# A change to a kernel

A Trainium2 kernel in raw Bass. Each change is traced through the code before it is run; then its result is given, and at the end why.

## The inputs

From the reference program:

~~~python
D_MODEL = 1024
BATCH = 1
SEQ = 512
DEPTH = 1
CHUNK = 64
RWKV_HEADS = 16
RWKV_HEAD_DIM = 64
RWKV_DIM = RWKV_HEADS * RWKV_HEAD_DIM
DECAY_LORA = 64
ICL_LORA = 64
GATE_LORA = 128
RWKV_COLS = 3 * RWKV_DIM + DECAY_LORA + ICL_LORA + GATE_LORA
RWKV_SPLITS = (RWKV_DIM, 2 * RWKV_DIM, 3 * RWKV_DIM, 3 * RWKV_DIM + DECAY_LORA, 3 * RWKV_DIM + DECAY_LORA + ICL_LORA)
GN_EPS = 64e-5
ATT_HQ = 16
ATT_HKV = 4
ATT_GROUP = ATT_HQ // ATT_HKV
ATT_DH = 64
WINDOW = 128
WINDOW_CHUNKS = WINDOW // CHUNK
Q_COLS = ATT_HQ * ATT_DH
KV_COLS = ATT_HKV * ATT_DH
QKV_COLS = Q_COLS + 2 * KV_COLS
N_BRANCH = 2
GATE_COLS = N_BRANCH * D_MODEL
IN_COLS = RWKV_COLS + QKV_COLS + GATE_COLS
D_FF = 2816
CONV_WIDTH = 3
RMS_EPS = 1e-6
NEG_INF = -1e30
kernel_name = 'hybrid_rwkv7_swa_sink_convffn'
_drawn_inputs = setup_inputs
def setup_inputs(seed: int = 0) -> dict:
    key = jax.random.key(seed)
    ks = jax.random.split(key, 32)
    f32 = jnp.float32
    L = DEPTH
    def nrm(k, shape, scale):
        return jax.random.normal(k, shape, f32) * scale
    return {
        'x': nrm(ks[0], (BATCH, SEQ, D_MODEL), 1.0),
        'norm1_g': 1.0 + nrm(ks[1], (L, D_MODEL), 0.05),
        'w_in': nrm(ks[2], (L, D_MODEL, IN_COLS), D_MODEL ** -0.5),
        'rwkv_mu': jax.random.uniform(ks[3], (L, RWKV_COLS), f32),
        'w0': jax.random.uniform(ks[4], (L, RWKV_DIM), f32, -6.0, 0.0),
        'w2': nrm(ks[5], (L, DECAY_LORA, RWKV_DIM), 0.1),
        'a0': nrm(ks[6], (L, RWKV_DIM), 0.5),
        'a2': nrm(ks[7], (L, ICL_LORA, RWKV_DIM), ICL_LORA ** -0.5),
        'g2': nrm(ks[8], (L, GATE_LORA, RWKV_DIM), GATE_LORA ** -0.5),
        'k_k': 0.85 + nrm(ks[9], (L, RWKV_DIM), 0.05),
        'k_a': 1.0 + nrm(ks[10], (L, RWKV_DIM), 0.05),
        'r_k': nrm(ks[11], (L, RWKV_HEADS, RWKV_HEAD_DIM), 0.1),
        'lnx_w': 1.0 + nrm(ks[12], (L, RWKV_DIM), 0.05),
        'lnx_b': nrm(ks[13], (L, RWKV_DIM), 0.02),
        'b_qkv': nrm(ks[14], (L, QKV_COLS), 0.02),
        'attn_sink': nrm(ks[15], (L, ATT_HQ), 1.0),
        'gate_b': nrm(ks[16], (L, GATE_COLS), 0.1),
        'w_proj_a': nrm(ks[17], (L, RWKV_DIM, D_MODEL), RWKV_DIM ** -0.5),
        'w_proj_b': nrm(ks[18], (L, Q_COLS, D_MODEL), Q_COLS ** -0.5),
        'w_out': nrm(ks[19], (L, D_MODEL, D_MODEL), D_MODEL ** -0.5),
        'norm2_g': 1.0 + nrm(ks[20], (L, D_MODEL), 0.05),
        'w_up': nrm(ks[21], (L, D_MODEL, 2 * D_FF), D_MODEL ** -0.5),
        'conv_w': nrm(ks[22], (L, CONV_WIDTH, 2 * D_FF), CONV_WIDTH ** -0.5),
        'conv_b': nrm(ks[23], (L, 2 * D_FF), 0.02),
        'w_down': nrm(ks[24], (L, D_FF, D_MODEL), D_FF ** -0.5),
        'normf_g': 1.0 + nrm(ks[25], (D_MODEL,), 0.05),
    }
def setup_inputs(seed=0):
    import zlib
    import numpy as np
    out = dict(_drawn_inputs(seed))
    spreads = {}
    factors = {'w2': 4.484,
     'k_k': 4.216,
     'k_a': 3.26,
     'lnx_w': 3.757,
     'lnx_b': 8.0,
     'b_qkv': 4.393,
     'attn_sink': 8.0,
     'gate_b': 4.425,
     'conv_b': 4.033}
    for name, (base, spread) in spreads.items():
        noise = np.random.default_rng([zlib.crc32(name.encode()), seed]).standard_normal(out[name].shape)
        drawn = base * np.exp(spread * noise) if base else spread * noise
        out[name] = __import__('jax').numpy.asarray(drawn.astype(out[name].dtype))
    for name, factor in factors.items():
        out[name] = (out[name] * factor).astype(out[name].dtype)
    return out
~~~

## The kernel

This version passes the check below. Parts that the changes do not touch are left out, as marked.

~~~python
from contextlib import ExitStack, contextmanager
import numpy as np
import concourse.bass as bass
from concourse import mybir
F32 = mybir.dt.float32
F32R = mybir.dt.float32r
F16 = mybir.dt.float16
U32 = mybir.dt.uint32
ALU = mybir.AluOpType
ACT = mybir.ActivationFunctionType
AX = mybir.AxisListType.X
P = 128
T = 512
D = 1024
KT = D // P
NT = T // P
C = 128
HD = 64
PAIRS = 8
DFF = 2816
FT = DFF // P
RW = 3328
QKV = 1536
AC = 64
# ... lines 25 to 28 left out
RAW, HL = 4, 2
N_AUX, N_QKV, N_RKV, N_GATE, N_PROJ, N_OUT, N_UP = 0, 2, 14, 38, 54, 70, 78
N_DOWN = N_UP + 2 * FT
N_END = N_DOWN + 3 * KT
DOWN_K = (8, 8, FT - 16)
PARAMS, N_PAR = {}, 0
# ... lines 35 to 37 left out
    PARAMS[_name] = (N_PAR, _n)
    N_PAR += _n
PAR_ROWS = (126, 88, 88)
class Chain:
    def __init__(self, eng, sem):
        self.eng, self.sem, self.base, self.k = eng, sem, 0, 0
    def __call__(self, ins):
        self.k += 1
        ins.then_inc(self.sem, 1)
# ... lines 47 to 55 left out
def build(nc, x, norm1_g, w_in, rwkv_mu, w0, w2, a0, a2, g2, k_k, k_a, r_k, lnx_w, lnx_b,
          b_qkv, attn_sink, gate_b, w_proj_a, w_proj_b, w_out, norm2_g, w_up, conv_w,
          conv_b, w_down, normf_g, out):
    with ExitStack() as ctx:
        def sb(name, shape, dt=F32):
            return ctx.enter_context(nc.sbuf_tensor(name, shape, dt))
        def sem(name):
            return ctx.enter_context(nc.semaphore(name))
        ident = sb("ident", [P, P])
# ... lines 65 to 78 left out
        eps_col = sb("eps_col", [P, 2])
        sink = sb("sink", [P, 8])
        lora = sb("lora", [P, D])
        g2s = sb("g2s", [P, D])
        lora_w_in = sb("lora_w_in", [P, T])
        lora_a_in = sb("lora_a_in", [P, T])
        lora_g_in = sb("lora_g_in", [P, T])
        raw = sb("raw", [P, RAW, KT, P])
        whi = sb("whi", [P, HL, KT, P], F32R)
# ... lines 88 to 93 stand in the diff
        K = 1024
        def size(shape, dt):
            return (int(np.prod(shape[1:])) * (2 if dt == F16 else 4) + 31) // 32 * 32
        def at(off, name, shape, dt=F32):
            assert off + size(shape, dt) <= arena_bytes, name
            return nc.alloc_sbuf_tensor_at(name, shape, dt, offset=base + off)
        def taker(off, end):
            place = [off]
            def take(name, shape, dt=F32):
                t = at(place[0], name, shape, dt)
                place[0] += size(shape, dt)
                assert place[0] <= end, name
                return t
            return take
        XHL, ZR, QR, KVR = 0, 32 * K, 80 * K, 96 * K
# ... lines 109 to 117 left out
        rows = at(QR + 4 * K, "rows", [P, 3, P])
        mixed = at(WR, "mixed", [P, 2, T])
        gst = at(WR + 4 * K, "gst", [P, 2, T])
        take = taker(WR + 8 * K, arena_bytes)
# ... lines 122 to 131 left out
        take = taker(KVR, arena_bytes)
# ... lines 133 to 145 left out
        take = taker(XHL, ZR)
# ... lines 147 to 159 left out
        up = take("up", [P, 4, HD])
        zp = take("zp", [P, 4, HD])
        state = take("state", [P, P])
        stm = take("stm", [P, P])
        lorap = take("lorap", [P, P])
# ... lines 165 to 171 stand in the diff
        yal = at(XHL + 16 * K, "yal", [P, KT, T], F32R)
        ybh = at(ZR + 16 * K, "ybh", [P, KT, T], F32R)
        ybl = at(ZR + 32 * K, "ybl", [P, KT, T], F32R)
        mh = at(ZR, "mh", [P, KT, T], F32R)
        ml = at(QR, "ml", [P, KT, T], F32R)
        gl = at(KVR, "gl", [P, 2, 2, T])
        gs = at(KVR + 28 * K + 8 * K, "gs", [P, 2, 2, T])
        ta = at(KVR + 8 * K, "ta", [P, 2, T])
        xblk = at(KVR + 12 * K, "xblk", [P, 2, NT, P])
        hh = at(ZR, "hh", [P, FT, T], F32R)
        hl = at(ZR + 2 * K * FT, "hl", [P, FT, T], F32R)
        X1 = ZR + 4 * K * FT
# ... lines 184 to 195 stand in the diff
        w_hi = sem("w_hi")
        w_lo = sem("w_lo")
        slot_done = sem("slot_done")
        ps_free = sem("ps_free")
# ... lines 200 to 204 left out
        rows_in = sem("rows_in")
# ... lines 206 to 232 left out
        pair_done = sem("pair_done")
# ... lines 234 to 284 left out
        yh_ready = sem("yh_ready")
        yl_ready = sem("yl_ready")
# ... lines 287 to 298 left out
        silu_ready = sem("silu_ready")
        h_ready = sem("h_ready")
        hh_ready = sem("hh_ready")
# ... lines 302 to 310 stand in the diff
        w_down_v = w_down[0].rearrange("(k p) c -> p k c", p=P)
        w_out_v = w_out[0].rearrange("(k p) c -> p k c", p=P)
        w_pa_v = w_proj_a[0].rearrange("(k p) c -> p k c", p=P)
        w_pb_v = w_proj_b[0].rearrange("(h k p) c -> h p k c", h=2, p=HD)
        w_q_v = w_in[0, :, RW:RW + D].rearrange("(k p) (h t c) -> h p k t c", p=P, h=2, c=HD)
        w_k_v = w_in[0, :, RW + D:RW + QKV].rearrange("(k p) (b h t c) -> b h p k t c", p=P, b=2,
                                                      h=2, c=HD)
        x_v = x[0].rearrange("(j p) c -> p j c", p=P)
        out_v = out[0].rearrange("(j p) c -> p j c", p=P)
        def flat(ap):
            return ap.rearrange("p a b -> p (a b)")
# ... lines 322 to 325 left out
        def _(sp):
            def load(n, b, pieces, reuse=True):
                if reuse:
                    sp.wait_ge(w_lo, n - 3)
                for dst, src in pieces:
                    sp.dma_start(dst, src).then_inc(loaded[b], 16)
            def by_k(b, src, kn=KT):
                h = kn // 2
                return [(raw[:, b, 0:h, :], src[:, 0:h]), (raw[:, b, h:kn, :], src[:, h:kn])]
            def by_col(b, lo, hi):
                return [(raw[:, b, :, 0:HD], lo), (raw[:, b, :, HD:P], hi)]
            for j in range(NT):
# ... lines 338 to 343 stand in the diff
                     reuse=n >= RAW)
            for u in range(4):
                b = (2 + u) % RAW
                kv, g = divmod(u, 2)
                load(N_QKV + 8 + u, b, by_col(b, w_k_v[kv][0][:, :, g, :], w_k_v[kv][1][:, :, g, :]))
            with sp.Fori(0, 6) as i:
                for u in range(4):
                    b = (2 + u) % RAW
# ... lines 352 to 357 left out
            with sp.Fori(0, 4) as i:
                for u in range(4):
                    b = (2 + u) % RAW
                    cols = bass.ts(i * 2 + u // 2, P)
# ... lines 362 to 371 left out
            with sp.Fori(0, FT // 2) as i:
                for u in range(4):
                    b = (2 + u) % RAW
                    src = w_up_v[:, :, (u % 2) * DFF:][:, :, bass.ts(i * 2 + u // 2, P)]
                    load(i * 4 + N_UP + u, b, by_k(b, src))
            with sp.Fori(0, 2) as i:
                for u in range(12):
                    b = (2 + u) % RAW
                    m, s = divmod(u, 3)
                    src = w_down_v[:, 8 * s:8 * s + DOWN_K[s], bass.ts(i * 4 + m, P)]
                    load(i * 12 + N_DOWN + u, b, by_k(b, src, DOWN_K[s]))
# ... lines 383 to 389 stand in the diff
        def _(pool):
            chain = Chain(pool, pool_chain)
# ... lines 392 to 396 left out
            diagonal(ident, 1.0)
            pool.wait_ge(pool_chain, chain.k)
            pool.memset(eps_col[:, 0:1], 1e-6).then_inc(consts, 1)
# ... lines 400 to 434 left out
            pool.memset(kc[HD:P, :, 0, :], 0.0).then_inc(consts, 1)
            pool.dma_start(lora[0:HD, :], w2[0]).then_inc(misc_in, 16)
            pool.dma_start(lora[HD:P, :], a2[0]).then_inc(misc_in, 16)
            pool.dma_start(g2s[:, :], g2[0]).then_inc(misc_in, 16)
            sv = attn_sink[0].rearrange("(half g ii b) -> b g ii half", half=2, g=2, ii=2)
            for b in range(2):
                for u in range(4):
                    g, ii = divmod(u, 2)
                    src = sv[b][g][ii:ii + 1].to_broadcast([HD, 2])
# ... lines 444 to 447 left out
            def gate_out(i, u):
                pool.wait_ge(ps_free, i * 2 + N_GATE + u + 1)
# ... lines 450 to 466 left out
            def to_chunk_end(n):
                k_p = z[:, bass.ds(n + 8, 1), :].rearrange("p a t -> p (a t)")
                pool.wait_ge(kmod_ready, n + 1)
                pool.tensor_tensor(k_p, z[:, bass.ds(n, 1), :].rearrange("p a t -> p (a t)"),
                                   kmod[:, :], ALU.mult).then_inc(rk_product, 1)
# ... lines 472 to 513 left out
            pool.wait_ge(pair_done, PAIRS)
# ... lines 515 to 530 left out
            pool.dma_start(gf[:, :], normf_g.rearrange("(o n) -> o n", o=1).to_broadcast([P, D]))\
                .then_inc(gf_in, 16)
            pool.wait_ge(gf_in, 16)
        @block.scalar
        def _(act):
            chain = Chain(act, act_chain)
            def split(n, b, hb, first=False):
                act.wait_ge(loaded[b], load_values(n, b))
# ... lines 539 to 544 stand in the diff
                              ("lb", lnx_b[0]), ("bg", gate_b[0])):
# ... lines 546 to 566 stand in the diff
                chain(act.activation(junk[:, :], xt[:, j, :], ACT.Square,
                                     accum_out=stat[:, j:j + 1]))
            act.activation(stat[:, 4:8], stat[:, 0:4], ACT.Sqrt, scale=1.0 / D,
                           bias=eps_col[:, 0:1]).then_inc(x_sq, 1)
            act.wait_ge(par_t, 1)
            act.activation(par[:, :], ps[7][:, 0:N_PAR], ACT.Copy).then_inc(par_ready, 1)
            act.wait_ge(par_ready, 1)
            split(0, 0, 0, first=True)
            split(1, 1, 1, first=True)
            for k in range(KT):
                act.wait_ge(x_t, k + 1)
                act.activation(xh[:, k, :], ps[2 + k % 4][:, :], ACT.Copy,
                               scale=col["g1"][:, k:k + 1]).then_inc(xh_ready, 1)
            def keep(dst, n, bank, mt):
                act.wait_ge(slot_done, n + 1)
                act.activation(dst, ps[bank][:, :], ACT.Copy, scale=omu[:, mt:mt + 1] if
                               isinstance(mt, int) else omu[:, bass.ds(mt, 1)]).then_inc(half_read, 1)
# ... lines 584 to 589 left out
            act.wait_ge(ps_free, 2)
# ... lines 591 to 593 left out
            def biased(dst, n, bank, func, bias):
                act.wait_ge(slot_done, n + 1)
                act.activation(dst, ps[bank][:, :], func, bias=bias).then_inc(ps_free, 1)
            oq = PARAMS["bq"][0]
            act.wait_ge(ps_free, N_QKV)
# ... lines 599 to 609 left out
            def window(c):
                act.activation(qc[:, :, :], q[:, :, bass.ds(c * AC, AC)], ACT.Copy,
                               scale=HD ** -0.5)
# ... lines 613 to 618 left out
            def values_back(c):
                act.wait_ge(vtok_ps, c + 1)
                act.activation(vtok[:, :, 0:4:3, :],
                               ps[4][:, 0:2 * P].rearrange("p (g h v) -> p g h v", g=2, h=2),
                               ACT.Copy).then_inc(vtok_ready, 1)
            def exponentials(c):
                act.wait_ge(sc_ready, c + 1)
                for u in range(8):
                    act.activation(sc[:, u, :], sc[:, u, :], ACT.Exp, bias=nmx[:, u:u + 1],
                                   accum_out=den[:, u:u + 1])
# ... lines 629 to 633 left out
            act.wait_ge(ps_free, N_RKV)
# ... lines 635 to 644 left out
            with act.Fori(1, 6) as i:
                for u in range(4):
                    rkv(i, u)
            act.wait_ge(ps_free, N_GATE)
            def attend(i, c, w, follow=2):
                def gate_tile(u):
                    n = i * 4 + N_GATE + 2 * w + u
# ... lines 652 to 657 stand in the diff
                        .then_inc(pt_ready, 1)
                if follow > 0:
                    exponentials(c + 1)
                split(i * 4 + N_GATE + 2 * w + 2, 2 * w, 0)
                gate_tile(0)
                if follow > 1:
                    window(c + 2)
                if follow > 0:
# ... lines 666 to 676 left out
            def key_square(n):
                act.activation(vfix[:, :], z[:, bass.ds(n + 16, 1), :], ACT.Copy)
                act.activation(t2[:, :], z[:, bass.ds(n + 8, 1), :], ACT.Square,
                               scale=pcol("kk", n)).then_inc(sq_ready, 1)
            def key_norm(n):
                act.wait_ge(ss_ps, n + 1)
                act.activation(knorm[:, :], ps[6][:, 0:2 * NT], ACT.Sqrt).then_inc(norm_ready, 1)
# ... lines 684 to 691 stand in the diff
                               bias=whalf[:, bass.ds(n, 1)]).then_inc(tanh_ready, 1)
            def rate_tanh(n):
                act.wait_ge(lora_ps, n * 2 + 2)
                act.activation(t1[:, :], ps[7][:, :], ACT.Tanh, scale=0.5,
                               bias=ahalf[:, bass.ds(n, 1)]).then_inc(tanh_ready, 1)
            def exponentials_of(n, par2):
# ... lines 698 to 703 left out
                act.activation(ei[:, :], t0[:, :], ACT.Exp, scale=-1.0).then_inc(exps_ready, 1)
                table(ACT.Sqrt)
            def norm_head(d):
                act.wait_ge(out_ps, d + 1)
                act.activation(ysb[:, :], ps[6][:, :], ACT.Copy).then_inc(y_copied, 1)
            def norm_square(d):
                act.wait_ge(yc_ready, d + 1)
                act.activation(ysq[:, :], ysb[:, :], ACT.Square).then_inc(ysq_ready, 1)
# ... lines 712 to 715 left out
            def copies(n, d):
# ... lines 717 to 719 left out
                act.activation(n1[:, :, :, :], gb[:, :, :, 0:C], ACT.Copy).then_inc(n1_ready, 1)
# ... lines 721 to 723 left out
                act.activation(flat(btok), ps[0][:, :], ACT.Copy).then_inc(tok_ready, 1)
                act.activation(flat(ktok), ps[1][:, :], ACT.Copy).then_inc(tok_ready, 1)
            def group(t, g):
                return t[:, 2 * g:2 * g + 2].rearrange("p j h t -> p (j h t)")
            def invert(n, par2, d, following=True):
                for lv in range(LEVELS):
# ... lines 730 to 738 left out
                    if lv == 3:
                        act.wait_ge(rk_product, n + 1)
                        act.activation(z[:, bass.ds(n + 8, 1), :], z[:, bass.ds(n + 8, 1), :],
                                       ACT.Copy, scale=pcol("rk", n)).then_inc(rk_ready, 1)
# ... lines 743 to 746 left out
                for g in range(2):
                    act.wait_ge(r_ps, n * 2 + g + 1)
                    act.activation(v1[:, 2 * g:2 * g + 2].rearrange("p j h t -> p (j h t)"),
                                   ps[2 * g][:, :], ACT.Copy).then_inc(r_ready, 1)
# ... lines 751 to 768 left out
            key_square(1)
            invert(0, 0, None)
            with act.Fori(0, 3) as i:
# ... lines 772 to 785 stand in the diff
                    if u % 2 == 0:
                        act.wait_ge(gate_in[u // 2], i * 32 + 32)
                        act.activation(flat(gs[:, u // 2]), flat(gl[:, u // 2]), ACT.Sigmoid)\
                            .then_inc(gate_ready, 1)
                    split(n + 2, u % RAW, u % 2)
                    if u % 2:
                        act.wait_ge(mix_ready, m + 1)
                        act.activation(mh[:, bass.ds(m, 1), :], ta[:, u // 2, :], ACT.Copy)\
                            .then_inc(mh_ready, 1)
            with act.Fori(0, 2) as i:
                for u in range(4):
                    n, m = i * 4 + N_OUT + u, i * 4 + u
                    split(n + 2, u % RAW, u % 2)
                    act.wait_ge(slot_done, n + 1)
# ... lines 800 to 805 stand in the diff
            for k in range(KT):
                act.wait_ge(xs_ready, k + 1)
                act.activation(xnh[:, k, :], sq1[:, k % 2, :], ACT.Copy,
                               scale=col["gn2"][:, k:k + 1]).then_inc(xnh_ready, 1)
            with act.Fori(0, FT // 2) as i:
                for u in range(4):
# ... lines 812 to 815 left out
                    act.activation(c[:, :], ps[u % 2][:, :], ACT.Identity,
                                   scale=par[:, bass.ds(j + (PARAMS["cw2"][0] + half), 1)],
                                   bias=par[:, bass.ds(j + (PARAMS["cb"][0] + half), 1)])\
                        .then_inc(half_read, 1)
                    if u % 2 == 0:
                        act.wait_ge(ps_free, n + 1)
                        act.activation(cg[:, :], cg[:, :], ACT.Silu).then_inc(silu_ready, 1)
                    else:
# ... lines 824 to 842 stand in the diff
            def split(n, b, hb):
                dve.wait_ge(w_hi, n + 1)
                dve.tensor_tensor(flat(wlo[:, hb]), flat(raw[:, b]), flat(whi[:, hb]).bitcast(F32),
                                  ALU.subtract).then_inc(w_lo, 1)
            def lo_part(dst, src, hi, s, k):
                dve.tensor_tensor(dst, src, hi.bitcast(F32), ALU.subtract).then_inc(s, k)
# ... lines 849 to 866 left out
            def shift(dst, n, bank, mt):
                dve.wait_ge(half_read, n + 1 if isinstance(n, int) and n < 2 else n - (N_RKV - 2) + 1)
                dve.scalar_tensor_tensor(dst[:, 1:T], ps[bank][:, 0:T - 1],
                                         par[:, bass.ds(mt + om, 1)], dst[:, 1:T], ALU.mult,
                                         ALU.add).then_inc(ps_free, 1)
# ... lines 872 to 878 left out
            def maxima(c):
                mask = notfirst[:, bass.ds(c * AC, P)].unsqueeze(1).to_broadcast([P, 4, P])
                dve.wait_ge(scores_ps, c + 1)
                for g in range(2):
                    last = dve.tensor_tensor(sc[:, 4 * g:4 * g + 4, :],
# ... lines 884 to 898 left out
            def rkv(i, u):
                n, m = i * 4 + N_RKV + u, i * 4 + u
                split(n + 2, u % RAW, u % 2)
                dst = z[:, m:m + 1, :] if isinstance(m, int) else z[:, bass.ds(m, 1), :]
                shift(dst.rearrange("p a t -> p (a t)"), n, u % 2, m)
            dve.wait_ge(ps_free, N_RKV)
# ... lines 905 to 1025 left out
            def invert(n, d, following=True):
                for lv in range(LEVELS):
# ... lines 1028 to 1033 left out
                    for g in range(2):
                        yg = yy[:, 2 * g:2 * g + 2].rearrange("p j h t -> p (j h) t")
                        dve.wait_ge(y_ps, n * (2 * LEVELS) + (2 * lv + g + 1))
                        dve.tensor_tensor(yg, ps[2 * g][:, :].rearrange("p (u t) -> p u t", t=C),
                                          yg if lv else
                                          ident16[:, :].unsqueeze(1).to_broadcast([P, 4, C]),
                                          ALU.add).then_inc(y_ready, 1)
# ... lines 1041 to 1048 left out
                for g in range(2):
                    dve.wait_ge(n_ps, n * 2 + g + 1)
                    dve.tensor_tensor(xf[:, 2 * g:2 * g + 2].rearrange("p j h t -> p (j h t)"),
                                      ps[2 * g][:, :],
                                      xx[:, 2 * g:2 * g + 2].rearrange("p j h t -> p (j h t)"),
                                      ALU.add).then_inc(xf_ready, 1)
            def scan(d, par2, pieces):
                pieces = list(pieces)
                def fill():
                    if pieces:
                        pieces.pop(0)()
                dve.memset(state[:, :], 0.0)
                dve.memset(stm[:, :], 0.0).then_inc(s_ready, 1)
                for j in range(NT):
                    dve.wait_ge(z_ps, d * NT + j + 1)
                    dve.tensor_copy(zp[:, 0:4:3, :],
                                    ps[4 + j % 2][:, 0:P].rearrange("p (h v) -> p h v", h=2))\
                        .then_inc(z_ready, 1)
                    fill()
                    dve.wait_ge(u_ps, d * NT + j + 1)
                    dve.tensor_copy(up[:, 0:4:3, :],
                                    ps[5 - j % 2][:, 0:P].rearrange("p (h v) -> p h v", h=2))\
                        .then_inc(u_ready, 1)
                    fill()
                    if j < NT - 1:
                        dve.wait_ge(s_ps, d * (NT - 1) + j + 1)
                        chain(dve.scalar_tensor_tensor(state[:, :], state[:, :],
                                                       dtot[:, par2, j:j + 1],
                                                       ps[4 + j % 2][:, 0:P], ALU.mult, ALU.add))
                        dve.scalar_tensor_tensor(stm[:, :], state[:, :], em[:, par2, j + 1:j + 2],
                                                 headones[:, :], ALU.mult, ALU.mult)\
                            .then_inc(s_ready, 1)
                        fill()
                for piece in pieces:
                    piece()
# ... lines 1084 to 1098 left out
            value_tokens(0)
            invert(0, None)
            with chain.loop(3, 2 * CHAINED) as i:
# ... lines 1102 to 1119 stand in the diff
                    split(n + 2, u % RAW, u % 2)
                    dve.wait_ge(slot_done, n + 1)
                    if u % 2 == 0:
                        dve.wait_ge(gate_ready, m + 1)
                        dve.tensor_tensor(ta[:, u // 2, :], ps[0][:, :], gs[:, u // 2, 0, :],
                                          ALU.mult).then_inc(ps_free, 1)
                    else:
                        dve.tensor_tensor(gs[:, u // 2, 1, :], ps[1][:, :], gs[:, u // 2, 1, :],
                                          ALU.mult).then_inc(ps_free, 1)
                        dve.wait_ge(ps_free, n + 1)
                        dve.tensor_tensor(ta[:, u // 2, :], ta[:, u // 2, :], gs[:, u // 2, 1, :],
                                          ALU.add).then_inc(mix_ready, 1)
# ... lines 1132 to 1135 left out
            with dve.Fori(0, 2) as i:
                for u in range(4):
                    n, m = i * 4 + N_OUT + u, i * 4 + u
                    split(n + 2, u % RAW, u % 2)
                    dve.wait_ge(ps_free, n + 1)
# ... lines 1141 to 1158 left out
            with chain.loop(FT // 2, 4) as i:
                for u in range(4):
# ... lines 1161 to 1168 left out
                    dve.scalar_tensor_tensor(
                        c[:, 2:T], ps[u % 2][:, 0:T - 2],
                        par[:, bass.ds(j + (PARAMS["cw0"][0] + half), 1)], c[:, 2:T],
                        ALU.mult, ALU.add).then_inc(ps_free, 1)
                    if u % 2:
                        dve.wait_ge(ps_free, n + 1)
                        dve.wait_ge(silu_ready, j + 1)
                        dve.tensor_tensor(cv[:, :], cv[:, :], cg[:, :], ALU.mult)\
                            .then_inc(h_ready, 1)
                        dve.wait_ge(hh_ready, j + 1)
# ... lines 1179 to 1203 stand in the diff
                        before_last=None, ready=None):
                pe.wait_ge(w_lo, n + 1)
                if first and tile_n is not None:
                    pe.wait_ge(ps_free, tile_n - 1)
                for k in range(kn):
# ... lines 1209 to 1215 left out
                    ins = pe.matmul(ps[bank][:, :], wlo[:, hb, k, :], hi(k), start=False,
                                    stop=last and k == kn - 1)
                ins.then_inc(slot_done, 1)
            pe.wait_ge(consts, 1)
            pe.wait_ge(rows_in, 16 * 21)
            o = 0
            for i, n in enumerate(PAR_ROWS):
                ins = pe.transpose(ps[7][:, o:o + n], rows[0:n, i, :], ident[0:n, 0:n])
                o += n
            ins.then_inc(par_t, 1)
            pe.wait_ge(x_scaled, NT)
            for k in range(KT):
                if k >= 4:
                    pe.wait_ge(xl_ready, k - 3)
                for j in range(NT):
                    ins = pe.transpose(ps[2 + k % 4][:, j * P:(j + 1) * P],
                                       xt[:, j, k * P:(k + 1) * P], ident[:, :])
                ins.then_inc(x_t, 1)
# ... lines 1234 to 1245 left out
            def attention_scores(c):
                pe.wait_ge(win_in, c + 1)
                for g in range(2):
                    for ii in range(2):
                        t = 4 * g + 2 * ii
                        ins = pe.matmul(ps[2 + g][:, ii * 2 * P:(ii + 1) * 2 * P],
                                        flat(qc[:, t:t + 2, :]), flat(kc[:, g, :, :]),
                                        start=True, stop=True)
                ins.then_inc(scores_ps, 1)
            def values(c):
                pe.wait_ge(vwin_in, c + 1)
                for g in range(2):
                    ins = pe.transpose(ps[4][:, g * P:(g + 1) * P], vc[:, g, :], ident[:, :])
                ins.then_inc(vtok_ps, 1)
# ... lines 1260 to 1264 left out
            def attend(i, c, w, last=False):
                n = i * 4 + N_GATE + 2 * w
                pe.wait_ge(probs_ready, c + 1)
                for u in range(8):
                    ins = pe.transpose(ps[5 + u // 4][:, (u % 4) * P:(u % 4 + 1) * P],
# ... lines 1270 to 1356 left out
            def invert(n, d, following=True):
# ... lines 1358 to 1420 left out
                for g in range(2):
                    pe.wait_ge(r_ready, n * 2 + g + 1)
                    for u in range(4):
                        j, h = 2 * g + u // 2, u % 2
                        ins = pe.matmul(ps[2 * g][:, u * C:(u + 1) * C], v1[:, j, h, :],
                                        xx[:, j, h, :], start=True, stop=True)
                    ins.then_inc(n_ps, 1)
            def scan(d, par2):
                pe.wait_ge(s_ready, d * NT + 1)
                for j in range(NT):
                    v_h = [flat(vp[:, j, 2 * h:2 * h + 2, :]) for h in range(2)]
                    z_h = [flat(zp[:, 2 * h:2 * h + 2, :]) for h in range(2)]
                    u_h = [flat(up[:, 2 * h:2 * h + 2, :]) for h in range(2)]
                    zb, ub, yb = ps[4 + j % 2][:, 0:P], ps[5 - j % 2][:, 0:P], \
                        ps[6][:, j * C:(j + 1) * C]
                    for h in range(2):
                        pe.matmul(zb, gk[:, j, h, 0:C], v_h[h], start=h == 0, stop=False)
                    if j:
                        pe.wait_ge(s_ready, d * NT + j + 1)
                    pe.matmul(zb, ar[:, par2, j, 0:C], stm[:, :], start=False, stop=True)\
                        .then_inc(z_ps, 1)
                    pe.matmul(yb, stm[:, :], ar[:, par2, j, C:2 * C], start=True, stop=False)
                    for h in range(2):
                        pe.matmul(yb, v_h[h], gk[:, j, h, C:2 * C], start=False, stop=False)
                    pe.wait_ge(z_ready, d * NT + j + 1)
                    pe.matmul(ub, xf[:, j, 0, :], z_h[0], start=True, stop=False)
                    pe.matmul(ub, xf[:, j, 1, :], z_h[1], start=False, stop=True)\
                        .then_inc(u_ps, 1)
                    if j < NT - 1:
                        pe.matmul(zb, ktok[:, j, :], vp[:, j, 0:4:3, :], start=True, stop=False)
                    pe.wait_ge(u_ready, d * NT + j + 1)
                    if j < NT - 1:
                        pe.matmul(zb, btok[:, j, :], up[:, 0:4:3, :], start=False, stop=True)\
                            .then_inc(s_ps, 1)
                    pe.matmul(yb, u_h[0], gb[:, j, 0, C:2 * C], start=False, stop=False)
                    ins = pe.matmul(yb, u_h[1], gb[:, j, 1, C:2 * C], start=False, stop=True)
                ins.then_inc(out_ps, 1)
# ... lines 1458 to 1473 left out
            pe.wait_ge(xf_ready, 2 * PAIRS)
# ... lines 1475 to 1480 left out
            with pe.Fori(0, 4) as i:
                for u in range(4):
                    n = i * 4 + N_PROJ + u
                    hi, lo = ((yah, yal), (ybh, ybl))[u % 2]
                    product(n, u % 2, u % 2, xs(hi), xs(lo), tile_n=n,
                            ready=(lambda k: pe.wait_ge(yl_ready, 4 * u + k // 2 + 1))
                            if u < 2 else None)
            with pe.Fori(0, 2) as i:
                for u in range(4):
                    n, m = i * 4 + N_OUT + u, i * 4 + u
                    def residual():
                        pe.wait_ge(xblk_in[u % 2], (i * 2 + u // 2) * 16 + 16)
                        for j in range(NT):
                            pe.matmul(ps[u % 2][:, j * P:(j + 1) * P], xblk[:, u % 2, j, :],
                                      ident[:, :], start=False, stop=False)
# ... lines 1496 to 1499 left out
            with pe.Fori(0, FT // 2) as i:
                for u in range(4):
# ... lines 1502 to 1507 stand in the diff
                    m, s = divmod(u, 3)
                    product(n, u % 2, m % 2, lambda k: hh[:, 8 * s + k, :],
                            lambda k: hl[:, 8 * s + k, :], kn=DOWN_K[s], first=s == 0,
# ... lines 1511 to 1524 stand in the diff
def kernel(**inputs):
    import concourse.bacc as bacc
# ... lines 1527 to 1537 left out
~~~

## The check

Each version is built for the chip and then run in the instruction-level simulator with its race detector on. The run must end, and the outputs must be finite and agree with the reference within bounds. A version can fail by a data race, a semaphore race, a deadlock, NaN or inf, wrong values, a read of memory that it has not written, or a refusal by the build. The simulator fills memory that was never written with NaN and refuses most reads of bytes that still belong to an earlier tile.

## Change 1, to the kernel above

~~~diff
--- before.py
+++ after.py
@@ -88,6 +88,7 @@
         wlo = sb("wlo", [P, HL, KT, P], F32R)
         stat = sb("stat", [P, 16])
         carrier = sb("carrier", [P, 8])
+        spare = sb("spare", [P, 1])
         arena_bytes = (nc.sbuf_top - nc.sbuf_base - 64) // 32 * 32
         arena = sb("arena", [P, arena_bytes // 4])
         base = nc.lookup_mloc(arena).addr
@@ -165,7 +166,6 @@
         g2p = take("g2p", [P, P])
         knorm = take("knorm", [P, 2 * NT])
         ystd = take("ystd", [P, 2 * NT])
-        spare = take("spare", [P, 1])
         em = take("em", [P, 2, NT])
         dtot = take("dtot", [P, 2, NT])
         yah = at(XHL, "yah", [P, KT, T], F32R)
@@ -184,12 +184,14 @@
         x1 = at(X1, "x1", [P, KT, T])
         sq1 = at(X1 + 16 * K, "sq1", [P, 2, T])
         rs1 = at(X1 + 20 * K, "rs1", [P, T])
+        junk2 = at(X1 + 16 * K, "junk2", [P, P])
+        ysums = at(X1 + 22 * K, "ysums", [P, NT, KT])
         xnh = at(XHL, "xnh", [P, KT, T], F32R)
         xnl = at(XHL + 16 * K, "xnl", [P, KT, T], F32R)
         cg = at(X1 + 22 * K, "cg", [P, T])
         cv = at(X1 + 24 * K, "cv", [P, T])
         gf = at(X1 + 26 * K, "gf", [P, D])
-        yt = at(ZR, "yt", [P, NT, D])
+        yt = at(XHL, "yt", [P, NT, D])
         gates = nc.dram_tensor("gates_scratch", (16, P, T), F32, kind="Internal").ap()
         ps = [ctx.enter_context(nc.psum_tensor(f"ps{b}", [P, T], F32)) for b in range(8)]
         loaded = [sem(f"loaded{b}") for b in range(RAW)]
@@ -302,9 +304,11 @@
         hl_ready = sem("hl_ready")
         gf_in = sem("gf_in")
         y_t = sem("y_t")
+        y_gained = sem("y_gained")
+        ysum_ready = sem("ysum_ready")
         y_sq = sem("y_sq")
         y_rms = sem("y_rms")
-        out_ready = sem("out_ready")
+        out_ready = [sem(f"out_ready{e}") for e in range(2)]
         stored = sem("stored")
         w_in_v = w_in[0].rearrange("(k p) c -> p k c", p=P)
         w_up_v = w_up[0].rearrange("(k p) c -> p k c", p=P)
@@ -338,6 +342,21 @@
                 sp.dma_start(xt[:, j, :], x_v[:, j, :]).then_inc(x_in[j], 16)
             for n in range(2):
                 load(n, n, by_k(n, w_in_v[:, :, 3 * D + n * P:3 * D + (n + 1) * P]), reuse=False)
+            o = PARAMS["bq"][0]
+            bq, bk = b_qkv[0][0:D], b_qkv[0][D:QKV]
+            bqv = bq.rearrange("(h t d) -> h t d", h=2, d=HD)
+            bkv = bk.rearrange("(b h t d) -> b h t d", b=2, h=2, d=HD)
+            for h in range(2):
+                dst = rows[:, 0, h * HD:(h + 1) * HD]
+                sp.dma_start(dst[o:o + 8], bqv[h]).then_inc(rows_in, 16)
+                sp.dma_start(dst[o + 8:o + 10], bkv[0][h]).then_inc(rows_in, 16)
+                sp.dma_start(dst[o + 10:o + 12], bkv[1][h]).then_inc(rows_in, 16)
+            for i in range(3):
+                src = conv_w[0][i].rearrange("(n p) -> n p", p=P)
+                dst = rows[(i % 2) * 44:(i % 2) * 44 + 44, 1 + i // 2, :]
+                sp.dma_start(dst, src).then_inc(rows_in, 16)
+            sp.dma_start(rows[44:88, 2, :], conv_b[0].rearrange("(n p) -> n p", p=P))\
+                .then_inc(rows_in, 16)
             for t in range(8):
                 n = N_QKV + t
                 load(n, n % RAW, by_col(n % RAW, w_q_v[0][:, :, t, :], w_q_v[1][:, :, t, :]),
@@ -383,7 +402,7 @@
             for n in range(N_END, N_END + 2):
                 load(n, n % RAW, by_k(n % RAW, w_down_v[:, 0:2, 0:P], 2))
             for j in range(NT):
-                sp.wait_ge(out_ready, j + 1)
+                sp.wait_ge(out_ready[j % 2], j // 2 + 1)
                 sp.dma_start(out_v[:, j, :], yt[:, j, :]).then_inc(stored, 16)
             sp.wait_ge(stored, 16 * NT)
         @block.gpsimd
@@ -539,6 +558,8 @@
                 if not first:
                     act.wait_ge(slot_done, n - 1)
                 act.activation(flat(whi[:, hb]), flat(raw[:, b]), ACT.Copy).then_inc(w_hi, 1)
+            def table(func):
+                act.activation(spare[:, :], eps_col[:, 0:1], func)
             for name, src in (("g1", norm1_g[0]), ("gn2", norm2_g[0]), ("mu", rwkv_mu[0]),
                               ("w0", w0[0]), ("a0", a0[0]), ("kk", k_k[0]), ("ka", k_a[0]),
                               ("rk", r_k[0].rearrange("h d -> (h d)")), ("lw", lnx_w[0]),
@@ -546,21 +567,6 @@
                 o, n = PARAMS[name]
                 act.dma_start(rows[o:o + n, 0, :], src.rearrange("(n p) -> n p", p=P))\
                     .then_inc(rows_in, 16)
-            o = PARAMS["bq"][0]
-            bq, bk = b_qkv[0][0:D], b_qkv[0][D:QKV]
-            bqv = bq.rearrange("(h t d) -> h t d", h=2, d=HD)
-            bkv = bk.rearrange("(b h t d) -> b h t d", b=2, h=2, d=HD)
-            for h in range(2):
-                dst = rows[:, 0, h * HD:(h + 1) * HD]
-                act.dma_start(dst[o:o + 8], bqv[h]).then_inc(rows_in, 16)
-                act.dma_start(dst[o + 8:o + 10], bkv[0][h]).then_inc(rows_in, 16)
-                act.dma_start(dst[o + 10:o + 12], bkv[1][h]).then_inc(rows_in, 16)
-            for i in range(3):
-                src = conv_w[0][i].rearrange("(n p) -> n p", p=P)
-                dst = rows[(i % 2) * 44:(i % 2) * 44 + 44, 1 + i // 2, :]
-                act.dma_start(dst, src).then_inc(rows_in, 16)
-            act.dma_start(rows[44:88, 2, :], conv_b[0].rearrange("(n p) -> n p", p=P))\
-                .then_inc(rows_in, 16)
             act.wait_ge(consts, 1)
             for j in range(NT):
                 act.wait_ge(x_in[j], 16)
@@ -652,6 +658,8 @@
                     act.wait_ge(gst_free[u], c + 1)
                     biased(gst[:, u, :], n, u, ACT.Identity,
                            par[:, bass.ds(i * 4 + og + 2 * w + u, 1)])
+                if follow == 0:
+                    table(ACT.Sqrt)
                 act.wait_ge(pt_ps, c + 1)
                 for g in range(2):
                     act.activation(flat(pt[:, 4 * g:4 * g + 4, :]), ps[5 + g][:, :], ACT.Copy)\
@@ -684,8 +692,6 @@
             def key_norm_back(n):
                 act.wait_ge(kn_ps, n + 1)
                 act.activation(kqn[:, :], ps[6][:, :], ACT.Copy).then_inc(kqn_ready, 1)
-            def table(func):
-                act.activation(spare[:, :], eps_col[:, 0:1], func)
             def decay_tanh(n):
                 act.wait_ge(lora_ps, n * 2 + 1)
                 act.activation(t0[:, :], ps[5][:, :], ACT.Tanh, scale=0.5,
@@ -772,14 +778,20 @@
                 step(i * 2 + 1, 1)
                 step(i * 2 + 2, 0)
             step(PAIRS - 1, 1, following=False)
+            def hi_part(dst, src, i):
+                act.activation(flat(dst[:, 2 * i:2 * i + 2]), flat(src[:, 2 * i:2 * i + 2]),
+                               ACT.Copy).then_inc(yh_ready, 1)
+            act.wait_ge(pair_done, 4)
+            for i in range(2):
+                hi_part(yah, z, i)
             norm_head(PAIRS - 1)
             norm_square(PAIRS - 1)
             deviation(PAIRS - 1)
             act.wait_ge(pair_done, PAIRS)
-            for dst, src in ((yah, z), (ybh, q)):
-                for i in range(4):
-                    act.activation(flat(dst[:, 2 * i:2 * i + 2]), flat(src[:, 2 * i:2 * i + 2]),
-                                   ACT.Copy).then_inc(yh_ready, 1)
+            for i in range(2, 4):
+                hi_part(yah, z, i)
+            for i in range(4):
+                hi_part(ybh, q, i)
             with act.Fori(0, 4) as i:
                 for u in range(4):
                     n, m = i * 4 + N_PROJ + u, i * 2 + u // 2
@@ -800,6 +812,7 @@
                     act.activation(x1[:, bass.ds(m, 1), :], ps[u % 2][:, :], ACT.Copy)
                     act.wait_ge(acc_ready, m + 1)
                     act.activation(sq1[:, 0, :], ps[u % 2][:, :], ACT.Square).then_inc(ps_free, 1)
+            table(ACT.Sqrt)
             act.wait_ge(tot_ps, 1)
             act.activation(rs1[:, :], ps[2][:, :], ACT.Sqrt, scale=1.0 / D, bias=eps_col[:, 0:1])\
                 .then_inc(rms_ready, 1)
@@ -824,19 +837,27 @@
                         act.wait_ge(h_ready, j + 1)
                         act.activation(hh[:, bass.ds(j, 1), :], cv[:, :], ACT.Copy)\
                             .then_inc(hh_ready, 1)
-            with act.Fori(0, 2) as i:
-                for u in range(12):
-                    split(i * 12 + N_DOWN + u + 2, u % RAW, u % 2)
-            for j in range(NT):
-                act.wait_ge(y_t, j + 1)
-                for h in range(2):
-                    chain(act.activation(sq1[:, 0, :], ps[2 + 2 * (j % 2) + h][:, :], ACT.Square,
-                                         accum_out=stat[:, 2 * j + h:2 * j + h + 1]))
-                act.activation(stat[:, 8 + j:9 + j], stat[:, 2 * j:2 * j + 1], ACT.Identity,
-                               bias=stat[:, 2 * j + 1:2 * j + 2]).then_inc(y_sq, 1)
-                act.wait_ge(y_sq, 2 * j + 1)
-                act.activation(stat[:, 8 + j:9 + j], stat[:, 8 + j:9 + j], ACT.Sqrt, scale=1.0 / D,
-                               bias=eps_col[:, 0:1]).then_inc(y_sq, 1)
+            def squares(t):
+                act.wait_ge(y_t, t + 1)
+                for j in range(NT):
+                    ins = act.activation(junk2[:, :], ps[2 + t % 2][:, j * P:(j + 1) * P],
+                                         ACT.Square, accum_out=ysums[:, j, t:t + 1])
+                ins.then_inc(y_sq, 1)
+            table(ACT.Sqrt)
+            for u in range(24):
+                split(N_DOWN + u + 2, u % RAW, u % 2)
+                if u % 12 in (3, 6, 9):
+                    squares(u // 3 - 1)
+                if u % 12 == 11:
+                    squares(u // 3)
+            act.wait_ge(ysum_ready, 1)
+            act.activation(stat[:, 4:8], stat[:, 0:4], ACT.Sqrt, scale=1.0 / D,
+                           bias=eps_col[:, 0:1]).then_inc(y_rms, 1)
+            act.wait_ge(ysum_ready, 2)
+            act.wait_ge(y_gained, KT)
+            for j in (1, 3):
+                act.activation(yt[:, j, :], yt[:, j, :], ACT.Copy, scale=stat[:, 8 + j:9 + j])\
+                    .then_inc(out_ready[1], 1)
         @block.vector
         def _(dve):
             chain = Chain(dve, dve_chain)
@@ -1102,18 +1123,22 @@
                 step(i * 2 + 1, 1)
                 step(i * 2 + 2, 0)
             step(PAIRS - 1, 1, following=False)
-            scan(PAIRS - 1, 1, [])
+            def y_lo(t, i):
+                dst, src, hi = ((yal, z, yah), (ybl, q, ybh))[t]
+                dve.wait_ge(yh_ready, 4 * t + i + 1)
+                lo_part(flat(dst[:, 2 * i:2 * i + 2]), flat(src[:, 2 * i:2 * i + 2]),
+                        flat(hi[:, 2 * i:2 * i + 2]), yl_ready, 1)
+            scan(PAIRS - 1, 1, [lambda: y_lo(0, 0), lambda: y_lo(0, 1)])
             centre(PAIRS - 1)
             add_bonus(PAIRS - 1)
             deviations(PAIRS - 1)
             scaled_output(PAIRS - 1)
             with_bonus(PAIRS - 1)
             gated(PAIRS - 1)
-            for t, (dst, src, hi) in enumerate(((yal, z, yah), (ybl, q, ybh))):
+            for t in range(2):
                 for i in range(4):
-                    dve.wait_ge(yh_ready, 4 * t + i + 1)
-                    lo_part(flat(dst[:, 2 * i:2 * i + 2]), flat(src[:, 2 * i:2 * i + 2]),
-                            flat(hi[:, 2 * i:2 * i + 2]), yl_ready, 1)
+                    if t or i >= 2:
+                        y_lo(t, i)
             with dve.Fori(0, 4) as i:
                 for u in range(4):
                     n, m = i * 4 + N_PROJ + u, i * 2 + u // 2
@@ -1179,25 +1204,37 @@
                         dve.tensor_tensor(hl[:, bass.ds(j, 1), :], cv[:, :],
                                           hh[:, bass.ds(j, 1), :].bitcast(F32),
                                           ALU.subtract).then_inc(hl_ready, 1)
+            dve.wait_ge(gf_in, 16)
+            def gained(t, b):
+                dve.wait_ge(y_t, t + 1)
+                cols = bass.ds(t * P, P)
+                ins = dve.tensor_tensor(yt[:, :, cols],
+                                        ps[2 + b][:, :].rearrange("p (j c) -> p j c", c=P),
+                                        gf[:, cols].unsqueeze(1).to_broadcast([P, NT, P]),
+                                        ALU.mult)
+                ins.then_inc(y_gained, 1)
             with dve.Fori(0, 2) as i:
                 for u in range(12):
                     n = i * 12 + N_DOWN + u
                     split(n + 2, u % RAW, u % 2)
+                    if u in (3, 6, 9):
+                        gained(i * 4 + u // 3 - 1, (u // 3 - 1) % 2)
                     if u % 3 == 2:
                         m = i * 4 + u // 3
                         xm = x1[:, bass.ds(m, 1), :]
                         dve.wait_ge(slot_done, n + 1)
                         dve.tensor_tensor(xm, xm, ps[(u // 3) % 2][:, :], ALU.add)\
                             .then_inc(ps_free, 1)
-            dve.wait_ge(gf_in, 16)
-            for j in range(NT):
-                dve.wait_ge(y_sq, 2 * j + 2)
-                chain(dve.reciprocal(stat[:, 12 + j:13 + j], stat[:, 8 + j:9 + j]))
-                for h in range(2):
-                    last = dve.scalar_tensor_tensor(
-                        yt[:, j, h * T:(h + 1) * T], ps[2 + 2 * (j % 2) + h][:, :],
-                        stat[:, 12 + j:13 + j], gf[:, h * T:(h + 1) * T], ALU.mult, ALU.mult)
-                last.then_inc(out_ready, 1)
+                gained(i * 4 + 3, 1)
+            dve.wait_ge(y_sq, KT)
+            dve.tensor_reduce(stat[:, 0:4], ysums[:, :, :], AX, ALU.add).then_inc(ysum_ready, 1)
+            dve.wait_ge(y_rms, 1)
+            dve.reciprocal(stat[:, 8:12], stat[:, 4:8]).then_inc(ysum_ready, 1)
+            dve.wait_ge(ysum_ready, 2)
+            dve.wait_ge(y_gained, KT)
+            for j in (0, 2):
+                dve.tensor_scalar(yt[:, j, :], yt[:, j, :], stat[:, 8 + j:9 + j], None, ALU.mult)\
+                    .then_inc(out_ready[0], 1)
         @block.tensor
         def _(pe):
             def product(n, hb, bank, hi, lo, kn=KT, first=True, last=True, tile_n=None,
@@ -1502,6 +1539,13 @@
                     n = i * 4 + N_UP + u
                     product(n, u % 2, u % 2, xs(xnh), xs(xnl), tile_n=n,
                             ready=(lambda k: pe.wait_ge(xnl_ready, k + 1)) if u == 0 else None)
+            def turn_output(t, b):
+                pe.wait_ge(ps_free, t + (N_DOWN + 1))
+                for j in range(NT):
+                    ins = pe.transpose(ps[2 + b][:, j * P:(j + 1) * P],
+                                       x1[:, bass.ds(t, 1), j * P:(j + 1) * P]
+                                       .rearrange("p a t -> p (a t)"), ident[:, :])
+                ins.then_inc(y_t, 1)
             with pe.Fori(0, 2) as i:
                 for u in range(12):
                     n = i * 12 + N_DOWN + u
@@ -1511,14 +1555,9 @@
                             last=s == 2, tile_n=i * 4 + N_DOWN + m,
                             ready=(lambda k: pe.wait_ge(hl_ready, 8 * s + k + 1)) if m == 0
                             else None)
-            pe.wait_ge(ps_free, N_DOWN + KT)
-            for j in range(NT):
-                if j >= 2:
-                    pe.wait_ge(out_ready, j - 1)
-                for k in range(KT):
-                    ins = pe.transpose(ps[2 + 2 * (j % 2) + k // 4][:, (k % 4) * P:(k % 4 + 1) * P],
-                                       x1[:, k, j * P:(j + 1) * P], ident[:, :])
-                ins.then_inc(y_t, 1)
+                    if s == 0 and m:
+                        turn_output(i * 4 + m - 1, (m - 1) % 2)
+                turn_output(i * 4 + 3, 1)
 _INS = ["x", "norm1_g", "w_in", "rwkv_mu", "w0", "w2", "a0", "a2", "g2", "k_k", "k_a", "r_k",
         "lnx_w", "lnx_b", "b_qkv", "attn_sink", "gate_b", "w_proj_a", "w_proj_b", "w_out",
         "norm2_g", "w_up", "conv_w", "conv_b", "w_down", "normf_g"]
~~~

### Trace

1. Hunks in order.
 - `spare` moves from the XHL taker to its own SBUF tensor.
 - New `junk2` (512 B at X1+16K) and `ysums` (128 B at X1+22K). `yt` moves from ZR to XHL.
 - New semaphores `y_gained` and `ysum_ready`. `out_ready` becomes two.
 - Ten `rows` loads move from ACT to SP. The final SP waits use `out_ready[j % 2]`.
 - `table` is defined earlier, with new calls in `attend`, before `rs1` and before the down splits.
 - `yah`/`yal` for pairs 0 to 3 are made around the last scan.
 - The output stage is restructured per 128-column tile t: PE `turn_output` into ps[2]/ps[3], ACT `squares`, DVE `gained`, then reduce, sqrt, reciprocal and scaling.

2. `rows` loads. PE waits for `rows_in` at 16*21. The moved block is 6 + 4 = 10 DMAs, ten before and ten after, so the total is unchanged. Destinations and sources are the same, and no wait was removed with them.

3. `spare` and `table`. Can a call precede `eps_col`? All calls follow `act.wait_ge(consts, 1)`, and `eps_col[:, 0:1]` is what `consts` signals first. `spare` is touched by ACT alone. The arena shrinks by at most a few tens of bytes. The total cannot be formed from the printed lines.

4. Early `hi_part`. ACT waits for `pair_done` 4, then writes yah pairs 0 to 3: 4*512*4 = 8 KiB at XHL+0. DVE pieces write yal pairs 0 to 3 at XHL+16K to 24K during the last scan. The XHL taker also holds `up`, `zp`, `state`, `stm`, `em` and `dtot`, which live in that scan. Do these lie inside the written ranges? The takes before `up` are left out, so their offsets are not known. No fault can be claimed here. Some risk remains.

5. Counts there: `y_lo(0, 0)` waits for `yh_ready` 1 and `y_lo(0, 1)` for 2. ACT issues both before `norm_head`, which waits for the scan, so there is no cycle. The later `y_lo` calls are (0,2), (0,3), then t=1 with i=0..3, so `yl_ready` still reaches 8 in the order PE expects.

6. `yt` at XHL is 4*1024*4 = 16 KiB, exactly over `xnh`. PE reads `xnh` in the up products. `gained(0)` waits for `y_t` 1, set by a transpose after all of those, and matmuls complete in program order. Closed by `dve.wait_ge(y_t, t + 1)`.

7. `ysums` lies over `cg`. The last DVE read of `cg` carries `h_ready`, and ACT waits `act.wait_ge(h_ready, j + 1)` before it leaves the up loop. `junk2` lies over `sq1`, whose users all finish before the first up product ends. Both are ordered before `squares(0)`.

8. Is each tile squared once? u=3 gives t=0, u=6 gives 1, u=9 gives 2, u=11 gives 3; u=15 gives 4, 18 gives 5, 21 gives 6, 23 gives 7. That is eight `y_sq` increments, matching `dve.wait_ge(y_sq, KT)`. All eight columns of `ysums` are written for each j. `gained` also runs for t=0..7.

9. Deadlock on the first trip? ACT finishes split u=3 (tile N_DOWN+5), which needs `slot_done` N_DOWN+4, so product N_DOWN+3 is done. PE then enters `turn_output(0)` and needs `ps_free` N_DOWN+1. DVE gives that at u=2 after a split needing `w_hi` N_DOWN+5, supplied by ACT split u=2. `gained(0)` follows DVE split u=3, whose `w_hi` is already there. At the half's end, `turn_output(3)` needs `ps_free` N_DOWN+4. DVE gives it at u=11 after split N_DOWN+13, which ACT issues before `squares(3)`. The last splits N_END and N_END+1 have their loads and `slot_done` N_END. No cycle appears.

10. Can `turn_output(t)` overwrite a bank still being read? For t=2 it follows product N_DOWN+9, needing `w_lo` N_DOWN+10, hence ACT split u=7. `squares(0)` was issued after split u=3, and ACT's queue is strict FIFO. DVE issues `gained(0)` at u=3, before its `ps_free` at u=8. For t=4, product N_DOWN+15 needs ACT split u=13, after `squares(2)` at u=9. For t=7, product N_DOWN+23 needs split u=21, after `squares(5)` at u=18. PE against the readers is ordered.

11. What of the two readers against each other? ACT: `act.wait_ge(y_t, t + 1)`, then it reads `ps[2 + t % 2][:, j * P:(j + 1) * P]` four times. DVE: `dve.wait_ge(y_t, t + 1)`, then it reads all of `ps[2 + b]`. For t=0 both take ps[2] over 128 partitions; for t=1 ps[3]; for t=7 ps[3]. Does anything order them? `y_sq` is waited for by DVE only after the loop, and `y_gained` by ACT only after it. The splits order each pair only against neighbouring tiles. Both engines can be parked on the same `y_t` value and be released by one increment.

12. The removed code had that order: ACT squared, raised `y_sq`, and DVE waited `2 * j + 2` before reading the banks. The diff drops this wait. The Trainium skill's PSUM page counts two engines on one bank and quadrant as a collision, reads against reads included: error status, and wrong data for the readers. Reading disjoint columns does not help.

13. Remaining tail. Reduce raises `ysum_ready` to 1, ACT's Sqrt raises `y_rms`, and the reciprocal raises `ysum_ready` to 2. Each wait has one meaning. DVE scales j=0,2 and ACT j=1,3 after `y_gained` 8. SP waits for `out_ready[0]` and `out_ready[1]` at 1 then 2. `gained` has one PSUM input and one SBUF input, both fp32, which is legal. The `gf_in` wait now precedes the down loop; part of the pool code before that load is left out, but nothing printed there waits on the down stage.

14. Weighing: values, counts and slot reuse come out right. The one fault on printed lines is the unordered ACT and DVE access to banks 2 and 3, met first at t=0 on practically any schedule. The doubts are whether the checker treats two reads as a bank conflict, and the hidden XHL layout. The forecast is a PSUM bank conflict between `squares(0)` and `gained(0)`.

Verdict before the run: it fails with a data race (chance of passing: 46 in 100).

### Result

The version was refused by the build.

~~~text
AssertionError: a register-held lhsT / LDWEIGHTS address is not supported with float32 operands
  line 1575, in kernel: build(nc, *args)
  line 1238, in build: @block.tensor
  line 1559, in _: turn_output(i * 4 + m - 1, (m - 1) % 2)
  line 1545, in turn_output: ins = pe.transpose(ps[2 + b][:, j * P:(j + 1) * P],
~~~

## Why change 1 failed

Another version passed the same check. Against the failing version:

~~~diff
--- before.py
+++ after.py
@@ -184,7 +184,8 @@
         x1 = at(X1, "x1", [P, KT, T])
         sq1 = at(X1 + 16 * K, "sq1", [P, 2, T])
         rs1 = at(X1 + 20 * K, "rs1", [P, T])
-        junk2 = at(X1 + 16 * K, "junk2", [P, P])
+        ot = at(X1 + 16 * K, "ot", [P, 2, T])
+        junk2 = at(X1 + 23 * K, "junk2", [P, NT, P])
         ysums = at(X1 + 22 * K, "ysums", [P, NT, KT])
         xnh = at(XHL, "xnh", [P, KT, T], F32R)
         xnl = at(XHL + 16 * K, "xnl", [P, KT, T], F32R)
@@ -839,8 +840,10 @@
                             .then_inc(hh_ready, 1)
             def squares(t):
                 act.wait_ge(y_t, t + 1)
+                if t:
+                    act.wait_ge(y_sq, t)
                 for j in range(NT):
-                    ins = act.activation(junk2[:, :], ps[2 + t % 2][:, j * P:(j + 1) * P],
+                    ins = act.activation(junk2[:, j, :], ps[2 + t % 2][:, j * P:(j + 1) * P],
                                          ACT.Square, accum_out=ysums[:, j, t:t + 1])
                 ins.then_inc(y_sq, 1)
             table(ACT.Sqrt)
@@ -1206,7 +1209,7 @@
                                           ALU.subtract).then_inc(hl_ready, 1)
             dve.wait_ge(gf_in, 16)
             def gained(t, b):
-                dve.wait_ge(y_t, t + 1)
+                dve.wait_ge(y_sq, t + 1)
                 cols = bass.ds(t * P, P)
                 ins = dve.tensor_tensor(yt[:, :, cols],
                                         ps[2 + b][:, :].rearrange("p (j c) -> p j c", c=P),
@@ -1223,7 +1226,8 @@
                         m = i * 4 + u // 3
                         xm = x1[:, bass.ds(m, 1), :]
                         dve.wait_ge(slot_done, n + 1)
-                        dve.tensor_tensor(xm, xm, ps[(u // 3) % 2][:, :], ALU.add)\
+                        dve.tensor_tensor(ot[:, (u // 3) % 2, :].unsqueeze(1), xm,
+                                          ps[(u // 3) % 2][:, :].unsqueeze(1), ALU.add)\
                             .then_inc(ps_free, 1)
                 gained(i * 4 + 3, 1)
             dve.wait_ge(y_sq, KT)
@@ -1543,8 +1547,7 @@
                 pe.wait_ge(ps_free, t + (N_DOWN + 1))
                 for j in range(NT):
                     ins = pe.transpose(ps[2 + b][:, j * P:(j + 1) * P],
-                                       x1[:, bass.ds(t, 1), j * P:(j + 1) * P]
-                                       .rearrange("p a t -> p (a t)"), ident[:, :])
+                                       ot[:, b, j * P:(j + 1) * P], ident[:, :])
                 ins.then_inc(y_t, 1)
             with pe.Fori(0, 2) as i:
                 for u in range(12):
~~~

The traceback ends in `turn_output(i * 4 + m - 1, (m - 1) % 2)`, at its `pe.transpose`. The data operand there is `x1[:, bass.ds(t, 1), j * P:(j + 1) * P]`. At the first call m is 1, so t is `i * 4 + 0`, and `i` comes from `pe.Fori(0, 2)`. The offset is therefore held in a register, and `x1` is allocated with the default `F32`.

The Trainium skill's TensorE page gives a transpose as `out = in.T @ identity` and a matmul as `lhsT.T @ rhs`, so the data being turned is the stationary operand. The deciding rule comes from the message: a register-held lhsT address is not supported with float32 operands. Waits and timing play no part in it.

The removed transpose also read fp32 `x1`, but as `x1[:, k, j * P:(j + 1) * P]` with `k` and `j` Python integers. That fixed address protected it.

The repair has DVE write its sum to `ot[:, (u // 3) % 2, :]`, and PE transposes `ot[:, b, j * P:(j + 1) * P]`, where `b` is 0 or 1 at build time. The register index stays on `xm`, a DVE operand. `ot` takes 4 KiB at X1+16K, and `junk2` moves off those bytes. This cures the fault, because the stationary address in `turn_output` is no longer register-held.

On a chip. The build refuses this version, so no program exists and nothing reaches a chip.

The trace in hindsight. Steps 9 and 10 followed `turn_output` only for waits and bank reuse, and step 13 tested operand legality for `gained` alone. No step asked whether `x1[:, bass.ds(t, 1), j * P:(j + 1) * P]` may feed a transpose. The trace passed over the dynamic slice on PE without testing it. The diff sets the removed `x1[:, k, ...]` beside the new slice. The stationary operand printed in `product`, `wlo[:, hb, k, :]`, is also indexed by Python integers inside `pe.Fori`, which was a weak hint, though the rule itself is stated only by the message.

The counts in steps 8 to 10 recount correctly. The second fault, in steps 11 and 12, rests on the printed waits: ACT and DVE both wait only for `y_t` before reading the same bank. It was not run, since the build stops first. The passing version does not have it, because `gained` there waits with `dve.wait_ge(y_sq, t + 1)`. Step 14 ranked it as the first failure, but a build refusal comes before any schedule. Its claim of one fault on printed lines is also false: besides the refused operand, it passes over the four Squares of `squares`, which all write `junk2[:, :]` with no wait between them, where the removed code put each Square through `chain`. Whether the check would report that was not run; the passing version gives each j its own slice of `junk2` and waits for `y_sq` between tiles.

To carry over. When a change moves a PE transpose or matmul into a `Fori` loop, check whether its stationary operand, which for a transpose is the data, gets a register-held offset while its dtype is float32. The build here refuses that combination.
